# A change to a kernel

A Trainium2 kernel in raw Bass. Each change is traced through the code before it is run; then its result is given, and at the end why.

## The inputs

From the reference program:

~~~python
D_MODEL = 1024
BATCH = 1
SEQ = 512
DEPTH = 2
N_MIXERS = 2
N_A_LAYERS = (DEPTH + 1) // 2
N_B_LAYERS = DEPTH // 2
RMS_EPS = 1e-6
GLA_HEADS = 4
GLA_DK = D_MODEL // 2 // GLA_HEADS
GLA_DV = D_MODEL // GLA_HEADS
GLA_GATE_RANK = 16
GLA_TAU = 16.0
GLA_CHUNK = 64
GLA_IN = 2 * GLA_HEADS * GLA_DK + 2 * GLA_HEADS * GLA_DV + GLA_GATE_RANK
SWA_HEAD_DIM = 64
SWA_Q_HEADS = D_MODEL // SWA_HEAD_DIM
SWA_KV_HEADS = 2
SWA_GROUP = SWA_Q_HEADS // SWA_KV_HEADS
SWA_WINDOW = 128
SWA_BLOCK = 128
ROPE_THETA = 500000.0
ROPE_DIM = SWA_HEAD_DIM // 4
SWA_IN = (SWA_Q_HEADS + 2 * SWA_KV_HEADS) * SWA_HEAD_DIM
PEER_HEADS = 8
PEER_N_KEYS = 128
PEER_N_EXPERTS = PEER_N_KEYS * PEER_N_KEYS
PEER_QDIM = 128
PEER_HALF = PEER_QDIM // 2
PEER_TOPK = 16
PEER_TOKEN_BLOCK = 128
kernel_name = "hybrid_gla_swa_peer_trunk"
_drawn_inputs = setup_inputs
def setup_inputs(seed: int = 0) -> dict:
    key = jax.random.key(seed)
    ks = jax.random.split(key, 20)
    f32 = jnp.float32
    D = D_MODEL
    def w(k, shape, fan_in):
        return jax.random.normal(k, shape, f32) * (fan_in ** -0.5)
    def gain(k, shape):
        return 1.0 + 0.02 * jax.random.normal(k, shape, f32)
    return {
        "x": jax.random.normal(ks[0], (BATCH, SEQ, D), f32),
        "positions": jnp.broadcast_to(jnp.arange(SEQ, dtype=jnp.int32), (BATCH, SEQ)),
        "ln_mix": gain(ks[1], (DEPTH, D)),
        "ln_ffn": gain(ks[2], (DEPTH, D)),
        "gla_w_in": w(ks[3], (N_A_LAYERS, D, GLA_IN), D),
        "gla_w_alpha": w(ks[4], (N_A_LAYERS, GLA_GATE_RANK, GLA_HEADS * GLA_DK), GLA_GATE_RANK),
        "gla_b_alpha": 0.1 * jax.random.normal(ks[5], (N_A_LAYERS, GLA_HEADS * GLA_DK), f32),
        "gla_norm": gain(ks[6], (N_A_LAYERS, GLA_HEADS, GLA_DV)),
        "gla_w_out": w(ks[7], (N_A_LAYERS, GLA_HEADS * GLA_DV, D), GLA_HEADS * GLA_DV),
        "swa_w_in": w(ks[8], (N_B_LAYERS, D, SWA_IN), D),
        "swa_b_in": 0.02 * jax.random.normal(ks[9], (N_B_LAYERS, SWA_IN), f32),
        "swa_q_norm": gain(ks[10], (N_B_LAYERS, SWA_HEAD_DIM)),
        "swa_k_norm": gain(ks[11], (N_B_LAYERS, SWA_HEAD_DIM)),
        "swa_sinks": 0.5 * jax.random.normal(ks[12], (N_B_LAYERS, SWA_Q_HEADS), f32),
        "swa_w_out": w(ks[13], (N_B_LAYERS, SWA_Q_HEADS * SWA_HEAD_DIM, D), SWA_Q_HEADS * SWA_HEAD_DIM),
        "swa_b_out": 0.02 * jax.random.normal(ks[14], (N_B_LAYERS, D), f32),
        "peer_w_q": w(ks[15], (DEPTH, D, PEER_HEADS * PEER_QDIM), D),
        "peer_keys": w(ks[16], (DEPTH, PEER_HEADS, 2, PEER_N_KEYS, PEER_HALF), PEER_HALF),
        "peer_u": w(ks[17], (DEPTH, PEER_N_EXPERTS, D), D),
        "peer_v": w(ks[18], (DEPTH, PEER_N_EXPERTS, D), D),
    }
def setup_inputs(seed=0):
    import zlib
    import numpy as np
    out = dict(_drawn_inputs(seed))
    spreads = {}
    factors = {'ln_ffn': 8.0,
     'gla_norm': 5.104,
     'swa_b_in': 3.134,
     'swa_q_norm': 8.0,
     'swa_k_norm': 8.0,
     'swa_sinks': 148.375,
     'swa_b_out': 3.37,
     'peer_w_q': 3.1,
     'peer_keys': 3.089,
     'peer_u': 3.403,
     'peer_v': 3.084}
    for name, (base, spread) in spreads.items():
        noise = np.random.default_rng([zlib.crc32(name.encode()), seed]).standard_normal(out[name].shape)
        drawn = base * np.exp(spread * noise) if base else spread * noise
        out[name] = __import__('jax').numpy.asarray(drawn.astype(out[name].dtype))
    for name, factor in factors.items():
        out[name] = (out[name] * factor).astype(out[name].dtype)
    return out
~~~

## The kernel

This version passes the check below. Parts that the changes do not touch are left out, as marked.

~~~python
from contextlib import ExitStack
from itertools import chain
import numpy as np
import concourse.bass as bass
from concourse import mybir
F32 = mybir.dt.float32
U32 = mybir.dt.uint32
I32 = mybir.dt.int32
ALU = mybir.AluOpType
ACT = mybir.ActivationFunctionType
AX = mybir.AxisListType.X
P = 128
D = 1024
SEQ = 512
BLOCKS = SEQ // P
KT = D // P
EPS = 1e-6
HEADS_A, DK, DV, CHUNK, RANK, TAU = 4, 128, 256, 64, 16, 16.0
# ... lines 19 to 34 left out
CUTS = 2
CUT = 8 // CUTS
# ... lines 37 to 48 left out
VECTOR = {
# ... lines 50 to 52 left out
    "gla": (
# ... lines 54 to 61 left out
def kind_of(s):
    return "first" if s == 0 else "gla" if s < BLOCKS - 1 else "swa"
# ... lines 64 to 67 left out
AT = {
    "gla": {
        "pe": {"hT": 7, "q0": 12, "q1": 24, "k0": 29, "k1": 38, "v0": 43, "v1": 45, "v2": 49, "v3": 52, "attn": 56,
               "r0": 56, "r1": 56, "r2": 60, "upd": 62, "r3": 62, "o0": 64, "o1": 64, "oT": 69, "out0": 71,
               "out1": 73, "out2": 76, "out3": 79, "h2T": 84, "pq0": 84, "sc0": 86, "pq1": 88, "sc1": 90, "pq2": 94,
               "sc2": 94, "pq3": 105, "sc3": 118},
        "act": {"sq": 6, "var": 8, "hT": 10, "lr": 28, "ln": 45, "decay": 49, "v": 56, "mask": 60, "silu": 66,
                "state1": 68, "osqrt": 68, "oT": 70, "x2": 83, "var2": 84, "h2T": 86, "ev0": 87, "ev1": 92, "ex0": 96,
# ... lines 76 to 83 left out
    "swa": {
        "pe": {"hT": 4, "q0": 13, "q1": 16, "q2": 18, "q3": 22, "kv": 25, "qT": 32, "s0": 34, "s1": 38, "pT0": 42,
               "s2": 42, "o0": 49, "pT1": 51, "s3": 51, "o1": 58, "pT2": 61, "o2": 64, "pT3": 67, "o3": 68, "oT": 70,
               "out0": 75, "out1": 82, "out2": 87, "out3": 87, "h2T": 92, "pq0": 93, "sc0": 95, "pq1": 96, "sc1": 99,
               "pq2": 100, "sc2": 111, "pq3": 112, "sc3": 120},
        "act": {"sq": 3, "var": 5, "hT": 9, "qsq": 27, "qvar": 29, "qT": 34, "p0": 42, "p1": 42, "pT0": 50, "p2": 53,
                "pT1": 53, "p3": 61, "pT2": 62, "pT3": 69, "oT": 76, "x2": 93, "var2": 93, "h2T": 93, "ev0": 96,
# ... lines 91 to 99 left out
    "first": {
        "pe": {"hT": 34, "q0": 37, "q1": 39, "k0": 43, "k1": 46, "v0": 54, "v1": 54, "v2": 60, "v3": 60, "attn": 61,
               "r0": 64, "r1": 66, "r2": 69, "upd": 70, "r3": 72, "o0": 74, "o1": 74, "oT": 76, "out0": 78,
               "out1": 80, "out2": 83, "out3": 86, "h2T": 89, "pq0": 90, "sc0": 90, "pq1": 92, "sc1": 92, "pq2": 96,
               "sc2": 103, "pq3": 104, "sc3": 116},
        "act": {"sq": 27, "var": 34, "hT": 37, "lr": 49, "ln": 54, "decay": 60, "v": 65, "mask": 73, "silu": 76,
                "state1": 77, "osqrt": 77, "oT": 80, "x2": 89, "var2": 89, "h2T": 90, "ev0": 93, "ev1": 96, "ex0": 96,
                "ev2": 99, "ex1": 108, "ev3": 116, "ex2": 123},
        "dve": {"var": 31, "h": 35, "absx": 54, "b": 60, "qd": 63, "mask": 64, "state0": 77, "state1": 78, "o": 79,
                "x2": 90, "var2": 90, "h2": 90, "pick00": 95, "pick01": 95, "pick02": 95, "pick03": 96, "pick04": 96,
                "pick05": 98, "pick06": 98, "pick07": 98, "pick10": 98, "pick11": 104, "pick12": 104, "pick13": 104,
                "pick14": 107, "pick15": 108, "pick16": 109, "pick17": 112, "pick20": 115, "pick21": 115,
                "pick22": 116, "pick23": 117, "pick24": 121, "pick25": 121, "pick26": 125, "pick27": 127},
    },
}
LATE_FROM = {"gla": ((3, 0), 3), "swa": ((3, 0), 3)}
LATE = {
    "pe": {"sc2": 0, "pq3": 0, "sc3": 12},
    "act": {"ex0": 0, "ex1": 0, "ev3": 1, "ex2": 12, "ex3": 26},
    "dve": {"pick00": 0, "pick01": 0, "pick02": 0, "pick03": 0, "pick04": 0, "pick05": 0, "pick06": 0, "pick07": 0,
            "pick10": 1, "pick11": 1, "pick12": 1, "pick13": 1, "pick14": 1, "pick15": 1, "pick16": 2, "pick17": 4,
            "pick20": 6, "pick21": 6, "pick22": 9, "pick23": 12, "pick24": 13, "pick25": 13, "pick26": 14,
            "pick27": 17, "pick30": 21, "pick31": 21, "pick32": 21, "pick33": 23, "pick34": 23, "pick35": 26,
            "pick36": 29, "pick37": 29},
}
def opening(engine):
    return {name: LATE[engine].get(name, name) for name in AT["gla"][engine]}
HEAD_START = {"pe": ["pq", "scores"], "act": ["pq", "gexp"], "dve": ["gshift", "experts"]}
LOWEST = -3.0e38
HIDDEN = -1e30
SELECT = {
    "pe": ["gain", "h2T_a", "h2T"] + [f"{w}{j}" for j in range(PARTS) for w in ("pq", "scores")],
    "act": ["sq2", "sqrt2", "h2T_a", "h2T"] + [f"pq{j}" for j in range(PARTS)],
    "dve": ["x2", "var2", "h2_a", "h2"],
}
CHOSEN = {
    "pe": [],
    "act": [f"gexp{j}" for j in range(PARTS)],
    "dve": [f"{w}{j}" for j in range(PARTS) for w in ("seen", "gshift", "experts")],
}
ATTEND = {
    "pe": ["s0", "s1", "pT0", "s2", "o0", "pT1", "s3", "o1", "pT2", "o2", "pT3", "o3"],
    "act": ["p0", "p1", "pT0", "p2", "pT1", "p3", "pT2", "pT3"],
# ... lines 143 to 149 stand in the diff
        "dve": ["var", "h_a", "h", "absx", "bdiff", "qd", "kf", "attn", "state0", "ovar", "o_a", "o", "state1"]
               + SELECT["dve"],
    },
    "swa": {
        "pe": ["hT_a", "hT", "q", "kv", "qT"] + ATTEND["pe"] + ["oT_a", "oT", "y"] + SELECT["pe"],
        "act": ["sq", "sqrt", "hT_a", "hT", "qsq", "qsqrt", "kprev", "qT"] + ATTEND["act"] + ["den", "oT_a", "oT"]
               + SELECT["act"],
        "dve": ["var", "h_a", "h", "qvar", "v", "qk"] + [f"m{g}" for g in range(4)] + ["o_a", "o"] + SELECT["dve"],
    },
}
class Prep:
    def __init__(self, kind, p):
        self.kind, self.p = kind, p
        self.layer = 0 if kind == "gla" else 1
        self.first = isinstance(p, int) and p == 0
    def value(self, engine, event):
        if event in CHOSEN[engine]:
            names = CHOSEN[engine]
            return self.p * len(names) + (self.layer * BLOCKS * len(names) + names.index(event) + 1
                                          + len(HEAD_START[engine]))
        names = EVENTS[self.kind][engine]
        base = 0 if self.kind == "gla" else BLOCKS * len(EVENTS["gla"][engine])
        return self.p * len(names) + (base + names.index(event) + 1)
    def strips_used(self, n):
        per = [f.count(None) for f in FREED]
        before = 0 if self.layer == 0 else BLOCKS * per[0]
        return self.p * per[self.layer] + (before + FREED[self.layer][:n + 1].count(None))
    def slot_uses(self, n):
        return self.p * STREAMED[self.layer] + (n + 1 + (0 if self.layer == 0 else BLOCKS * STREAMED[0])) - SLOTS
def alone(eng, passed):
    eng.sem_inc(passed, 1)
class Steps:
    def __init__(self, eng, sem, passed):
        self.eng, self.sem, self.passed, self.n = eng, sem, passed, 0
    def restart(self):
        alone(self.eng, self.passed)
        self.eng.sem_clear(self.sem)
        self.n = 0
    def mark(self, ins):
        self.n += 1
# ... lines 190 to 196 left out
def build(nc, x, positions, gain_mix, gain_ffn, strips0, strips1, w_lr, w_alpha, b_alpha, gla_gain,
# ... lines 198 to 201 left out
    with ExitStack() as ctx:
        def sb(name, shape, dt=F32):
            return ctx.enter_context(nc.sbuf_tensor(name, shape, dt))
        def sem(name):
            return ctx.enter_context(nc.semaphore(name))
# ... lines 207 to 215 left out
        resident = sb("resident", [P, RESIDENT, KT, STRIP])
        stream = sb("stream", [P, KT, STRIP])
        arena = sb("arena", [P, 6144])
        xc = sb("xc", [P, D])
        actT = sb("actT", [P, KT, P])
# ... lines 221 to 227 left out
        gmix = sb("gmix", [P, 2, KT])
        wlr = sb("wlr", [P, KT, RANK])
        balpha = sb("balpha", [P, HEADS_A])
        ggla = sb("ggla", [P, KT])
        lrT = sb("lrT", [RANK, P])
# ... lines 233 to 239 left out
        ps = ctx.enter_context(nc.psum_tensor("ps", [P, 6, 512], F32))
# ... lines 241 to 281 left out
        hn = area(5 * D, KT, P)
# ... lines 283 to 287 left out
        walpha = arena[0:RANK, 2048:2560]
# ... lines 289 to 306 left out
        s_qT = area(1152, KT, P)
# ... lines 308 to 334 left out
        def two_banks(a, b):
            return ps[:, a:b + 1, :].rearrange("p a n -> p (a n)")
        def said_by(eng, who, prep, event):
            eng.wait_ge((chosen if event in CHOSEN[who] else said)[who], prep.value(who, event))
        def before(prep):
            if prep.first and prep.layer == 1:
                return Prep("gla", BLOCKS - 1)
            return Prep(prep.kind, prep.p - 1)
        def in_ring(prep, n):
            return prep.first and prep.layer == 0 and RESIDENT <= n < RESIDENT + SLOTS
        def weight(prep, n):
            if n < RESIDENT:
                return resident[:, n]
            if in_ring(prep, n):
                return ring[:, n - RESIDENT, :].rearrange("p (k c) -> p k c", k=KT)
# ... lines 350 to 385 left out
        def _(sp):
# ... lines 387 to 423 left out
            def load_streamed(prep):
# ... lines 425 to 431 left out
                for n in range(STREAMED[prep.layer]):
                    if n == GAIN_AT[prep.layer]:
                        said_by(sp, "pe", prep, "oT")
# ... lines 435 to 440 left out
                    for c in range(CUTS):
# ... lines 442 to 447 left out
                        sp.dma_start(stream[:, c * CUT:(c + 1) * CUT, :].rearrange("p k c -> p (k c)"),
                                     strips[prep.layer][RESIDENT + n, :, c * CUT * STRIP:(c + 1) * CUT * STRIP])\
# ... lines 450 to 461 left out
            load_block(Prep("gla", 0))
            for dst, src in ((gmix[:], gain_mix), (wlr[:], w_lr), (balpha[:], b_alpha)):
                sp.dma_start(dst, src).then_inc(consts_loaded, 16)
            for n in range(RESIDENT):
                load_kept(Prep("gla", 0), n)
# ... lines 467 to 470 left out
            load_streamed(Prep("gla", 0))
            load_block(Prep("gla", 1))
            for s in range(BLOCKS - 2):
                preps(Prep("gla", s + 1), Prep("gla", s + 2))
                close(s, 0)
            preps(Prep("gla", BLOCKS - 1), Prep("swa", 0))
            close(BLOCKS - 2, 0)
            preps(Prep("swa", 0), Prep("swa", 1))
            close(BLOCKS - 1, 0)
            for s in range(BLOCKS, STAGES - 2):
                preps(Prep("swa", s - (BLOCKS - 1)), Prep("swa", s - (BLOCKS - 2)))
                close(s, 1)
            load_streamed(Prep("swa", BLOCKS - 1))
# ... lines 484 to 487 left out
        def _(pool):
# ... lines 489 to 529 left out
            def gathers(s, layer, begin, end):
                for i in range(begin, end):
# ... lines 532 to 535 left out
                    elif SAYS[0].get(RESIDENT + n, "r") not in ("r", "y", "pq0"):
                        said_by(pool, "pe", Prep("gla", 0), SAYS[0][RESIDENT + n])
# ... lines 538 to 543 left out
            for s in range(BLOCKS):
                stage(s, Prep("gla", s), 0)
            for s in range(BLOCKS, STAGES):
                stage(s, Prep("swa", s - BLOCKS), 1)
        @block.vector
        def _(dve):
            step = Steps(dve, own["dve"], passed["dve"])
            def say(prep, event, ins):
                ins.then_inc(said["dve"], 1)
# ... lines 553 to 555 left out
                said_by(dve, "dve", prep, event)
                return v
            def root(prep, n, v, sqrt_event):
                r, t, u = stat[:, 3, 0:n], stat[:, 4, 0:n], stat[:, 5, 0:n]
                said_by(dve, "act", prep, sqrt_event)
                step(dve.reciprocal(r, stat[:, 2, 0:n]))
                step(dve.tensor_tensor(t, r, r, ALU.mult))
                step(dve.tensor_tensor(u, t, v, ALU.mult))
                step(dve.tensor_scalar(t, u, -0.5, 1.5, ALU.mult, ALU.add))
                step(dve.tensor_tensor(v, r, t, ALU.mult))
                return v
            def normed(prep, at):
                yield at["var"]
                said_by(dve, "act", prep, "sq")
                v = variance(prep, 1, 1.0 / D, "var")
                yield at["h"]
                r = root(prep, 1, v, "sqrt")
                h = hn.rearrange("p k t -> p (k t)")
                for b, event in enumerate(("h_a", "h")):
                    half = slice(b * 512, (b + 1) * 512)
                    say(prep, event, dve.tensor_scalar(h[:, half], xc[:, half], r, None, ALU.mult))
            def gla(prep, at):
                step.restart()
                yield from normed(prep, at)
                yield at["absx"]
                said_by(dve, "pe", prep, "alpha")
                for h in range(HEADS_A):
                    step.mark(dve.tensor_scalar(g_b[:, h], ps[:, 5, h * P:(h + 1) * P], balpha[:, h:h + 1], None,
                                                ALU.add))
                step.settle()
                say(prep, "absx", dve.scalar_tensor_tensor(g_t, g_b, -1.0, g_b, ALU.mult, ALU.max))
                yield at["b"]
                said_by(dve, "act", prep, "ln")
                step(dve.scalar_tensor_tensor(g_b, g_b, 0.0, g_t, ALU.min, ALU.subtract))
                for h in range(HEADS_A):
                    step.mark(dve.tensor_tensor_scan(g_t[:, h], scan_keep[:], g_b[:, h], 0.0, ALU.mult, ALU.add))
                step.settle()
                chunks = g_t.rearrange("p h (c t) -> p (h c) t", c=P // CHUNK)
                say(prep, "bdiff", dve.tensor_tensor(
                    g_b.rearrange("p h (c t) -> p (h c) t", c=P // CHUNK),
                    chunks[:, :, CHUNK - 1:CHUNK].to_broadcast([P, HEADS_A * P // CHUNK, CHUNK]), chunks,
                    ALU.subtract))
                yield at["qd"]
                said_by(dve, "act", prep, "decay")
                q, k = ps[:, 2, :].rearrange("p (h t) -> p h t", h=HEADS_A), \
                    ps[:, 3, :].rearrange("p (h t) -> p h t", h=HEADS_A)
                step.mark(dve.scalar_tensor_tensor(g_qd, q, DK ** -0.5, g_eb, ALU.mult, ALU.mult))
                say(prep, "qd", dve.tensor_tensor(g_kinv, k, g_enb, ALU.mult))
                said_by(dve, "dve", prep, "qd")
                step.settle()
                say(prep, "kf", dve.tensor_tensor(g_kf, k, g_ef, ALU.mult))
                step(dve.memset(attnT, 0.0))
                yield at["mask"]
                said_by(dve, "pe", prep, "attn")
                alone(dve, passed["dve"])
                say(prep, "attn", dve.copy_predicated(
                    attnT, causal[:].bitcast(U32).rearrange("p (o t) -> p o t", o=1).to_broadcast([P, HEADS_A, P]),
                    ps[:, 4, :].rearrange("p (h t) -> p h t", h=HEADS_A)))
                yield at["state0"]
                said_by(dve, "pe", prep, "upd")
                last = g_eb.rearrange("p h (c t) -> p h c t", c=2)
                for h in range(HEADS_A):
                    i = dve.scalar_tensor_tensor(state1[:, h], state0[:, h], last[:, h, 0, CHUNK - 1:CHUNK],
                                                 two_banks(0, 1)[:, h * DV:(h + 1) * DV], ALU.mult, ALU.add)
                    if h < HEADS_A - 1:
                        step.mark(i)
                say(prep, "state0", i)
                said_by(dve, "dve", prep, "state0")
                step.settle()
                yield at["state1"]
                said_by(dve, "act", prep, "osq")
                v = variance(prep, HEADS_A, 1.0 / DV, "ovar")
                yield at["o"]
                r = root(prep, HEADS_A, v, "osqrt")
                for h in range(HEADS_A):
                    i = dve.scalar_tensor_tensor(g_o[:, h], two_banks(0, 1)[:, h * DV:(h + 1) * DV], r[:, h:h + 1],
                                                 g_r[:, h], ALU.mult, ALU.mult)
                    if h % 2 == 0:
                        step.mark(i)
                    else:
                        step.settle()
                        say(prep, ("o_a", "o")[h // 2], i)
                said_by(dve, "dve", prep, "o")
                said_by(dve, "pe", prep, "upd1")
                for h in range(HEADS_A):
                    i = dve.scalar_tensor_tensor(state0[:, h], state1[:, h], last[:, h, 1, CHUNK - 1:CHUNK],
                                                 two_banks(4, 5)[:, h * DV:(h + 1) * DV], ALU.mult, ALU.add)
                    if h < HEADS_A - 1:
# ... lines 644 to 648 left out
            def swa(prep, at):
# ... lines 650 to 661 left out
                k = ps[:, 2, 0:HEADS_KV * HD].rearrange("p (h d) -> p h d", h=HEADS_KV)
# ... lines 663 to 667 left out
                say(prep, "v", dve.tensor_copy(vv[:, 1, :], ps[:, 2, HEADS_KV * HD:2 * HEADS_KV * HD]))
# ... lines 669 to 687 left out
                for g in range(4):
# ... lines 689 to 694 left out
                    for par in range(2):
                        for j in range(2):
                            head = 4 * g + par + 2 * j
                            step.mark(dve.tensor_tensor_reduce(
                                s_p[g % 2][:, 2 * par + j], ps[:, par, j * 2 * P:(j + 1) * 2 * P], band[:],
# ... lines 700 to 729 left out
            def select(prep, at):
                yield at["x2"]
                said_by(dve, "pe", prep, "y")
                for b in range(2):
                    i = dve.tensor_tensor(xc[:, b * 512:(b + 1) * 512], xc[:, b * 512:(b + 1) * 512],
                                          ps[:, 4 + b, :], ALU.add)
# ... lines 736 to 746 left out
                for b, event in enumerate(("h2_a", "h2")):
                    half = slice(b * 512, (b + 1) * 512)
                    say(prep, event, dve.scalar_tensor_tensor(h_next[:, half], xc[:, half], r, ps[:, 2 + b, :], ALU.mult,
# ... lines 750 to 767 left out
            def choose(prep, at, part, heads, ahead=False):
# ... lines 769 to 774 left out
                def score(i):
                    h = heads[i % H] % PART
                    return ps[:, (0 if ahead else (4, 0)[part % 2]) + i // H, h * KEYS:(h + 1) * KEYS]
# ... lines 778 to 886 left out
            def preps(prep):
                return (gla if prep.kind == "gla" else swa)(prep, AT[prep.kind]["dve"])
# ... lines 889 to 956 left out
            rest = gla(Prep("gla", 0), opening("dve"))
# ... lines 958 to 964 left out
            stage(0, 0, chain([piece], rest, gla(Prep("gla", 1), AT["first"]["dve"])))
            for s in range(1, BLOCKS - 1):
                stage(s, 0, together(tail(Prep("gla", s)), preps(Prep("gla", s + 1))))
            stage(BLOCKS - 1, 0, together(tail(Prep("gla", BLOCKS - 1)), preps(Prep("swa", 0))))
            for s in range(BLOCKS, STAGES - 1):
                stage(s, 1, together(tail(Prep("swa", s - BLOCKS)), preps(Prep("swa", s - (BLOCKS - 1)))))
            stage(STAGES - 1, 1, tail(Prep("swa", BLOCKS - 1)))
        @block.scalar
        def _(act):
            step = Steps(act, own["act"], passed["act"])
            def say(ins):
                ins.then_inc(said["act"], 1)
# ... lines 977 to 979 left out
            def turned(prep, event, gain=None, bank=0):
                for b, part in enumerate((event + "_a", event)):
                    said_by(act, "pe", prep, part)
                    ks = range(b * CUT, (b + 1) * CUT)
                    if gain is None:
                        say(act.activation(actT[:, ks[0]:ks[-1] + 1, :].rearrange("p k t -> p (k t)"), ps[:, bank + b, :],
                                           ACT.Copy))
                        continue
                    for k in ks:
                        i = act.activation(actT[:, k, :], ps[:, bank + b, (k % CUT) * P:(k % CUT + 1) * P], ACT.Copy,
# ... lines 990 to 994 left out
            def normed(prep, at):
# ... lines 996 to 999 left out
                say(act.activation(actT[:].rearrange("p k t -> p (k t)"), xc[:], ACT.Square,
# ... lines 1001 to 1003 left out
                yield at["hT"]
                turned(prep, "hT", gmix[:, prep.layer])
            def gla(prep, at):
                step.restart()
                yield from normed(prep, at)
                yield at["lr"]
                said_by(act, "pe", prep, "lr")
                say(act.activation(lrT[:], ps[0:RANK, 4, 0:P], ACT.Copy))
# ... lines 1012 to 1030 left out
                said_by(act, "pe", prep, "kfT")
                say(act.activation(g_kft, ps[:, 5, :].rearrange("p (h t) -> p h t", h=HEADS_A), ACT.Copy))
# ... lines 1033 to 1048 left out
                yield at["oT"]
                turned(prep, "oT", ggla, 2)
                yield from select(prep, at)
            def swa(prep, at):
# ... lines 1053 to 1060 left out
                i = act.activation(s_sq[:, HEADS_Q:].rearrange("p h d -> p (h d)"), ps[:, 2, 0:HEADS_KV * HD],
# ... lines 1062 to 1070 left out
                step(act.activation(kT[:, :, P:2 * P], ps[:, 2, 0:HEADS_KV * P].rearrange(
# ... lines 1072 to 1094 left out
                yield at["oT"]
                turned(prep, "oT")
                yield from select(prep, at)
            def select(prep, at):
# ... lines 1099 to 1105 left out
                def turn_out(j):
                    yield at[f"ev{j}"]
                    said_by(act, "pe", prep, f"pq{j}")
                    say(act.activation(pqT[:, PART * j:PART * (j + 1), :], ps[:, 2:4, (j % 2) * P:(j % 2 + 1) * P],
                                       ACT.Copy))
                upto = late_from(prep)[1]
                if prep.first and prep.layer == 0:
                    yield at["ev0"]
                    began_by(act, "pe", "pq")
                    act.activation(pqT[:, 0, :], ps[:, 2, 0:P], ACT.Copy).then_inc(chosen["act"], 1)
                    said_by(act, "pe", prep, "pq0")
                    say(act.activation(pqT[:, 1, :], ps[:, 3, 0:P], ACT.Copy))
# ... lines 1118 to 1144 left out
            def preps(prep):
                return (gla if prep.kind == "gla" else swa)(prep, AT[prep.kind]["act"])
# ... lines 1147 to 1182 left out
            rest = gla(Prep("gla", 0), opening("act"))
# ... lines 1184 to 1191 left out
            stage(0, 0, Prep("gla", 1), chain([piece], rest, gla(Prep("gla", 1), AT["first"]["act"])))
            for s in range(1, BLOCKS - 1):
                stage(s, 0, Prep("gla", s + 1), together(tail(Prep("gla", s)), preps(Prep("gla", s + 1))))
            stage(BLOCKS - 1, 0, Prep("swa", 0), together(tail(Prep("gla", BLOCKS - 1)), preps(Prep("swa", 0))))
            for s in range(BLOCKS, STAGES - 1):
                stage(s, 1, Prep("swa", s - (BLOCKS - 1)),
                      together(tail(Prep("swa", s - BLOCKS)), preps(Prep("swa", s - (BLOCKS - 1)))))
            stage(STAGES - 1, 1, None, tail(Prep("swa", BLOCKS - 1)))
        @block.tensor
        def _(pe):
            def say(ins):
                ins.then_inc(said["pe"], 1)
            def used_up(ins):
                ins.then_inc(strip_used, 1)
            def turn(src, bank=0, ready=None):
                for k in range(KT):
                    if ready and k % CUT == 0:
                        said_by(pe, "dve", ready[0], ready[1] + ("_a", "")[k // CUT])
                    i = pe.transpose(ps[:, bank + k // 4, (k % 4) * P:(k % 4 + 1) * P], src[:, k, :], ident[:])
                    if ready and k % CUT == CUT - 1:
                        say(i)
                if not ready:
                    say(i)
            def stay_awake(prep, count):
                if prep.first and prep.layer == 0:
                    for _ in range(count):
                        pe.transpose(acc[:, 0:P], ident[:], ident[:])
            def strip(prep, n):
                if n < RESIDENT and prep.first:
                    pe.wait_ge(res_loaded[n], 16 * (prep.layer + 1))
                return weight(prep, n)
            def cut_loaded(prep, n, c):
                if in_ring(prep, n):
                    pe.wait_ge(ring_loaded[n - RESIDENT], 16)
                elif n >= RESIDENT:
                    pe.wait_ge(slot_loaded[c], prep.slot_uses(n - RESIDENT) * 16)
            def cut_done(n, c, ins):
                if n >= RESIDENT and c < CUTS - 1:
                    used_up(ins)
            def left(prep, n, bank, side):
# ... lines 1232 to 1239 stand in the diff
                return i
            def query(prep, j):
                n = pq0(prep) + j
                w = strip(prep, n)
                for cut in range(CUTS):
                    cut_loaded(prep, n, cut)
                    if j == 0:
                        said_by(pe, "act", prep, ("h2T_a", "h2T")[cut])
                    for c in range(2):
                        i = query_part(w, j, c, cut)
                    cut_done(n, cut, i)
                return i
            def query_part(w, j, c, cut):
                for k in range(cut * CUT, (cut + 1) * CUT):
                    i = pe.matmul(ps[:, 2 + c, (j % 2) * P:(j % 2 + 1) * P], w[:, k, c * P:(c + 1) * P],
                                  actT[:, k, :], start=(k == 0), stop=(k == KT - 1))
                return i
            def first_head(prep):
                w = strip(prep, pq0(prep))
                for cut in range(CUTS):
                    cut_loaded(prep, pq0(prep), cut)
                    said_by(pe, "act", prep, ("h2T_a", "h2T")[cut])
                    i = query_part(w, 0, 0, cut)
                i.then_inc(chosen["pe"], 1)
                pe.wait_ge(keys_loaded, 16)
                began_by(pe, "act", "pq")
                for half in range(2):
                    rows = slice(half * HALF, (half + 1) * HALF)
                    i = pe.matmul(ps[:, half, 0:KEYS], pqT[rows, 0, :], keysT[rows, 0, :], start=True, stop=True)
                i.then_inc(chosen["pe"], 1)
                for cut in range(CUTS):
                    i = query_part(w, 0, 1, cut)
                    cut_done(pq0(prep), cut, i)
                return i
            def right(prep, n, dst, bias=None, after=None):
                w = strip(prep, n)
                if bias is not None:
                    pe.matmul(dst, ones[0:1, :], bias, start=True, stop=False)
                for k in range(KT):
                    if k % CUT == 0:
                        cut_loaded(prep, n, k // CUT)
                        if after:
                            said_by(pe, "act", prep, after + ("_a", "")[k // CUT])
                    i = pe.matmul(dst, actT[:, k, :], w[:, k, :], start=(k == 0 and bias is None),
                                  stop=(k == KT - 1))
                    if k % CUT == CUT - 1:
                        cut_done(n, k // CUT, i)
                return i
            def normed(prep, at):
                yield at["hT"]
                if not (prep.first and prep.layer == 0):
                    said_by(pe, "dve", before(prep), "seen3")
                turn(hn, 0, (prep, "h"))
# ... lines 1293 to 1315 stand in the diff
                say(i)
                yield at["attn"]
                said_by(pe, "dve", prep, "qd")
                for h in range(HEADS_A):
                    i = pe.matmul(ps[:, 4, h * P:(h + 1) * P], g_kinv[:, h], g_qd[:, h], start=True, stop=True)
                say(i)
                said_by(pe, "dve", prep, "kf")
                for h in range(HEADS_A):
                    i = pe.transpose(ps[:, 5, h * P:(h + 1) * P], g_kf[:, h], ident[:])
                say(i)
                def update(c):
                    rows = slice(c * CHUNK, (c + 1) * CHUNK)
                    for h in range(HEADS_A):
                        m = pe.matmul(two_banks(4 * c, 4 * c + 1)[:, h * DV:(h + 1) * DV],
                                      g_kft[rows, h, :], g_v[rows, h, :], start=True, stop=True)
                    say(m)
                for n in range(4):
                    yield at[f"r{n}"]
                    i = right(prep, 8 + n, two_banks(2, 3)[:, n * STRIP:(n + 1) * STRIP])
                    if 8 + n >= RESIDENT and n < 3:
                        used_up(i)
                    if n == 2:
                        yield at["upd"]
                        said_by(pe, "act", prep, "kf")
                        said_by(pe, "dve", prep, "attn")
                        update(0)
                say(i)
                for h in range(HEADS_A):
                    if h % 2 == 0:
                        yield at[f"o{h // 2}"]
                        said_by(pe, "dve", prep, "state0")
                    o = two_banks(0, 1)[:, h * DV:(h + 1) * DV]
                    pe.matmul(o, attnT[:, h], g_v[:, h], start=True, stop=True)
                    if not prep.first:
                        pe.matmul(o[0:CHUNK], g_qd[:, h, 0:CHUNK], state0[:, h], start=False, stop=True,
                                  skip_group_check=True)
                    i = pe.matmul(o[CHUNK:P], g_qd[:, h, CHUNK:P], state1[:, h], start=False, stop=True,
                                  skip_group_check=True)
                say(i)
                update(1)
                yield at["oT"]
                stay_awake(prep, 24)
                turn(g_o.rearrange("p h (a t) -> p (h a) t", t=P), 2, (prep, "o"))
                yield from select(prep, at)
            def swa(prep, at):
                yield from normed(prep, at)
                for n in range(4):
# ... lines 1363 to 1365 left out
                    i = right(prep, n, two_banks(0, 1)[:, n * STRIP:(n + 1) * STRIP],
                              bias_q[:, n * STRIP:(n + 1) * STRIP], None if n else "hT")
                say(i)
                yield at["kv"]
                say(right(prep, 4, ps[:, 2, 0:STRIP], bias_kv))
                yield at["qT"]
                said_by(pe, "dve", prep, "qk")
                for h in range(HEADS_KV):
                    pe.transpose(ps[:, 2, h * P:(h + 1) * P], s_kdup[:, h].rearrange("p a d -> p (a d)"), ident[:])
                turn(s_qk[:, 0:HEADS_Q].rearrange("p (k a) d -> p k (a d)", a=2))
                def score(g):
# ... lines 1377 to 1380 left out
                    for j in range(2):
                        for par in range(2):
                            i = pe.matmul(ps[:, par, j * 2 * P:(j + 1) * 2 * P],
# ... lines 1384 to 1386 left out
                def turn_p(g):
# ... lines 1388 to 1391 left out
                    for j in range(4):
                        for b in range(2):
                            m = 2 * j + b
                            i = pe.transpose(ps[:, 2 + m // 4, (m % 4) * P:(m % 4 + 1) * P],
                                             s_p[g % 2][:, j, b * P:(b + 1) * P], ident[:])
                    say(i)
                def weigh(g):
                    yield at[f"o{g}"]
                    said_by(pe, "act", prep, f"pT{g}")
                    for par in range(2):
                        for j in range(2):
                            h = 4 * g + 2 * j + par
                            for b in range(2):
                                i = pe.matmul(two_banks(4, 5)[:, h * HD:(h + 1) * HD],
                                              s_pT[g % 2][:, 2 * (2 * par + j) + b, :],
                                              vv[:, b, (g // 2) * HD:(g // 2 + 1) * HD],
                                              start=(b == 0), stop=(b == 1))
                    say(i)
                for event in ATTEND["pe"]:
                    yield from {"s": score, "pT": turn_p, "o": weigh}[event[:-1]](int(event[-1]))
                yield at["oT"]
                turn(s_o.rearrange("p (k a) d -> p k (a d)", a=2), 0, (prep, "o"))
                yield from select(prep, at)
            def spread_gain(prep):
                pe.wait_ge(gain_loaded, (prep.p + prep.layer * BLOCKS) * 16 + 16)
                for b in range(2):
                    i = pe.matmul(ps[:, 2 + b, :], ones[0:1, :], ffn_gain[:, b * 512:(b + 1) * 512], start=True,
                                  stop=True)
                say(i)
            def select(prep, at):
                n0 = out0(prep)
                for n in range(4):
                    yield at[f"out{n}"]
                    if n == 0 and prep.layer == 0:
                        said_by(pe, "dve", prep, "state1")
                    bias = bias_out[:, n * STRIP:(n + 1) * STRIP] if prep.layer else None
                    if prep.layer and n == 0:
                        pe.wait_ge(bias_loaded, prep.p * 16 + 16)
                    i = right(prep, n0 + n, two_banks(4, 5)[:, n * STRIP:(n + 1) * STRIP], bias, None if n else "oT")
                    if n0 + n >= RESIDENT and n < 3:
                        used_up(i)
# ... lines 1433 to 1441 stand in the diff
                    say(first_head(prep) if ahead else query(prep, j))
                    yield at[f"sc{j}"]
                    if j == 0:
                        pe.wait_ge(keys_loaded, (prep.p + prep.layer * BLOCKS) * 16 + 16)
                    said_by(pe, "act", prep, f"pq{j}")
                    if j == 1 and prep.first and prep.layer == 0:
                        began_by(pe, "dve", "gshift")
                    if j >= 2:
                        said_by(pe, "dve", prep, f"seen{j - 2}")
                    for half in range(2):
                        rows = slice(half * HALF, (half + 1) * HALF)
                        for h in range(1 if ahead else 0, PART):
                            i = pe.matmul(ps[:, (4, 0)[j % 2] + half, h * KEYS:(h + 1) * KEYS],
                                          pqT[rows, PART * j + h, :], keysT[rows, PART * j + h, :], start=True,
                                          stop=True)
                    say(i)
            def preps(prep):
                return (gla if prep.kind == "gla" else swa)(prep, AT[prep.kind]["pe"])
            def serve(s, layer):
                tensor = TENSOR[kind_of(s)]
                def part(r, picks):
                    if r == FOLD_AT and picks[0] == 0:
                        fold(s, VECTOR[kind_of(s)])
                    for i in picks:
                        if i not in tensor[r]:
                            continue
                        n = pick_number(s, r, i)
                        slot, turn = n % SLOTS, TURN_OF[n]
                        pe.wait_ge(diag_ready, turn + 1)
                        for b in range(2):
                            m = pe.matmul(acc[:, b * 512:(b + 1) * 512], diag[:, turn % 4, :],
                                          ring[:, slot, D + b * 512:D + (b + 1) * 512],
                                          start=(r == 0 and i == tensor[0][0]), stop=True, skip_group_check=True)
                        m.then_inc(used[slot], 1)
                return part
            def fold(s, vector):
                last = max(r for r in range(ROUNDS) if vector[r])
                released(pe, pick_number(s, last, vector[last][-1]))
                for b in range(2):
                    m = pe.matmul(acc[:, b * 512:(b + 1) * 512], ident[:], side[:, b * 512:(b + 1) * 512],
                                  start=False, stop=True, skip_group_check=True)
                m.then_inc(side_folded, 1)
            def stage(s, layer, pieces):
# ... lines 1485 to 1491 stand in the diff
            for piece in rest:
                if piece in LATE["pe"].values():
                    break
            stage(0, 0, chain([piece], rest, gla(Prep("gla", 1), AT["first"]["pe"])))
            for s in range(1, BLOCKS - 1):
                stage(s, 0, preps(Prep("gla", s + 1)))
            stage(BLOCKS - 1, 0, preps(Prep("swa", 0)))
            for s in range(BLOCKS, STAGES - 1):
                stage(s, 1, preps(Prep("swa", s - (BLOCKS - 1))))
            stage(STAGES - 1, 1, ())
def in_strips(w):
    n = w.shape[1] // STRIP
    return w.reshape(KT, P, n, STRIP).transpose(2, 1, 0, 3).reshape(n, P, KT * STRIP)
def kernel(x, positions, ln_mix, ln_ffn, gla_w_in, gla_w_alpha, gla_b_alpha, gla_norm, gla_w_out, swa_w_in, swa_b_in,
           swa_q_norm, swa_k_norm, swa_sinks, swa_w_out, swa_b_out, peer_w_q, peer_keys, peer_u, peer_v):
    from concourse import bacc
    from concourse.bass_utils import run_bass_kernel_spmd
    a = {k: np.asarray(v) for k, v in dict(
        x=x, positions=positions, ln_mix=ln_mix, ln_ffn=ln_ffn, w_in=gla_w_in, w_alpha=gla_w_alpha,
        b_alpha=gla_b_alpha, norm=gla_norm, w_out=gla_w_out, sw_in=swa_w_in, sb_in=swa_b_in, qn=swa_q_norm,
        kn=swa_k_norm, sinks=swa_sinks, sw_out=swa_w_out, sb_out=swa_b_out, wq=peer_w_q, keys=peer_keys,
        u=peer_u, v=peer_v).items()}
    wide = HEADS_A * (2 * DK + 2 * DV)
    keys = a["keys"].transpose(0, 2, 4, 1, 3).reshape(2, P, HEADS_P, KEYS)
    arrays = {
        "in_x": a["x"][0],
        "in_positions": a["positions"][0].reshape(BLOCKS, P).T,
        "in_gain_mix": a["ln_mix"].reshape(2, KT, P).transpose(2, 0, 1),
        "in_gain_ffn": a["ln_ffn"],
        "in_strips0": np.concatenate([in_strips(w) for w in (a["w_in"][0][:, :wide], a["w_out"][0], a["wq"][0])]),
        "in_strips1": np.concatenate([in_strips(w) for w in (a["sw_in"][0], a["sw_out"][0], a["wq"][1])]),
        "in_w_lr": a["w_in"][0][:, wide:].reshape(KT, P, RANK).transpose(1, 0, 2),
        "in_w_alpha": a["w_alpha"][0],
        "in_b_alpha": a["b_alpha"][0].reshape(HEADS_A, DK).T,
        "in_gla_gain": a["norm"][0].reshape(KT, P).T,
        "in_b_in": a["sb_in"],
        "in_b_out": a["sb_out"],
        "in_qk_gain": np.concatenate([a["qn"], a["kn"]], axis=1),
        "in_sinks": a["sinks"],
        "in_keys0": keys[0],
# ... lines 1532 to 1543 left out
~~~

## The check

Each version is built for the chip and then run in the instruction-level simulator with its race detector on. The run must end, and the outputs must be finite and agree with the reference within bounds. A version can fail by a data race, a semaphore race, a deadlock, NaN or inf, wrong values, a read of memory that it has not written, or a refusal by the build. The simulator fills memory that was never written with NaN and refuses most reads of bytes that still belong to an earlier tile.

## Change 1, to the kernel above

~~~diff
--- before.py
+++ after.py
@@ -143,7 +143,7 @@
 }
 EVENTS = {
     "gla": {
-        "pe": ["hT_a", "hT", "q", "lr", "k", "alpha", "v", "attn", "kfT", "upd", "r", "o", "upd1", "oT_a", "oT", "y"]
+        "pe": ["hT_a", "hT", "lr", "q", "alpha", "k", "v", "attn", "kfT", "upd", "r", "o", "upd1", "oT_a", "oT", "y"]
               + SELECT["pe"],
         "act": ["sq", "sqrt", "hT_a", "hT", "lr", "exp", "ln", "decay", "v", "kf", "silu", "osq", "osqrt", "oT_a", "oT"]
                + SELECT["act"],
@@ -1232,8 +1232,6 @@
                 w = strip(prep, n)
                 for c in range(2):
                     for k in range(KT):
-                        if n == 0 and c == 0 and k % CUT == 0:
-                            said_by(pe, "act", prep, ("hT_a", "hT")[k // CUT])
                         i = pe.matmul(ps[:, bank, (2 * side + c) * P:(2 * side + c + 1) * P],
                                       w[:, k, c * P:(c + 1) * P], actT[:, k, :], start=(k == 0),
                                       stop=(k == KT - 1))
@@ -1293,23 +1291,24 @@
             def gla(prep, at):
                 yield from normed(prep, at)
                 yield at["q0"]
-                stay_awake(prep, 4)
+                for k in range(KT):
+                    if k % CUT == 0:
+                        said_by(pe, "act", prep, ("hT_a", "hT")[k // CUT])
+                    i = pe.matmul(ps[0:RANK, 4, 0:P], wlr[:, k, :], actT[:, k, :], start=(k == 0), stop=(k == KT - 1))
+                say(i)
                 left(prep, 0, 2, 0)
                 yield at["q1"]
                 say(left(prep, 1, 2, 1))
-                for k in range(KT):
-                    i = pe.matmul(ps[0:RANK, 4, 0:P], wlr[:, k, :], actT[:, k, :], start=(k == 0), stop=(k == KT - 1))
-                say(i)
                 yield at["k0"]
-                left(prep, 2, 3, 0)
-                yield at["k1"]
-                say(left(prep, 3, 3, 1))
                 said_by(pe, "act", prep, "lr")
                 pe.wait_ge(small_loaded, (prep.p + prep.layer * BLOCKS) * 16 + 16)
                 for h in range(HEADS_A):
                     i = pe.matmul(ps[:, 5, h * P:(h + 1) * P], walpha[:, h * DK:(h + 1) * DK], lrT[:], start=True,
                                   stop=True)
                 say(i)
+                left(prep, 2, 3, 0)
+                yield at["k1"]
+                say(left(prep, 3, 3, 1))
                 for n in range(4):
                     yield at[f"v{n}"]
                     i = right(prep, 4 + n, two_banks(0, 1)[:, n * STRIP:(n + 1) * STRIP])
@@ -1433,9 +1432,8 @@
                 say(i)
                 spread_gain(prep)
                 yield at["h2T"]
-                stay_awake(prep, 10)
+                stay_awake(prep, 24)
                 turn(h_next.rearrange("p (k t) -> p k t", k=KT), 0, (prep, "h2"))
-                stay_awake(prep, 4)
                 for j in range(PARTS):
                     yield at[f"pq{j}"]
                     ahead = prep.first and prep.layer == 0 and j == 0
@@ -1485,7 +1483,7 @@
                 pe.wait_ge(acc_taken, s * 2 + 1)
                 beside(serve(s, layer), pieces)
             pe.wait_ge(consts_made, 2)
-            stay_awake(Prep("gla", 0), 26)
+            stay_awake(Prep("gla", 0), 46)
             pe.wait_ge(consts_made, N_CONST_MADE)
             pe.wait_ge(consts_loaded, 16 * N_CONST_LOADS)
             rest = gla(Prep("gla", 0), opening("pe"))
~~~

### Trace

1. Hunks in order.
 - `EVENTS["gla"]["pe"]`: `q, lr, k, alpha` becomes `lr, q, alpha, k`; the values on `said["pe"]` shift, the count does not.
 - `left`: the `hT_a`/`hT` waits go.
 - `gla` on the tensor engine: the `lr` matmuls (bank 4) and those waits move ahead of q (bank 2); the alpha matmuls (bank 5) move ahead of k (bank 3); `stay_awake(prep, 4)` goes.
 - `select`: `stay_awake` 10 then 4 becomes 24 before the `h2` turn.
 - Start: `stay_awake` 26 becomes 46.

2. Do the `say` calls match the list? The code says hT_a, hT, then `lr` after its loop, `q` after `left(prep, 1, 2, 1)`, `alpha` after the four-head loop, and `k` after `left(prep, 3, 3, 1)`. For `Prep("gla", 0)` these are values 3, 4, 5, 6, where they were q=3, lr=4, k=5, alpha=6. `value` uses `names.index`, so waiters by name follow. The counts agree.

3. Is `actT` read too early without the waits in `left`? The lr loop waits `hT_a` at k=0 and `hT` at k=4, before its matmuls on those halves. Strips 0 to 3 come later on the same queue, so every `left` read follows both waits. Closed by `said_by(pe, "act", prep, ("hT_a", "hT")[k // CUT])`.

4. Are `wlr` and bank 4 ready for the earlier lr? `consts_loaded` is awaited before `rest` is created. Bank 4 last held the even-part scores of the preceding block; `normed` waits its `seen3` before the turn, and `seen2` precedes `seen3` in `CHOSEN["dve"]`. The lr output is 16 partitions by 128 columns, in one bank. No fault is found here.

5. Alpha reads `lrT` after `said_by(pe, "act", prep, "lr")` and `walpha` after `small_loaded`; both waits moved with it. Bank 5 is read by the vector engine after `alpha`, while k writes bank 3, so those two do not meet in one bank. The later kfT write to bank 5 follows `qd`, which follows absx on the vector engine.

6. Who reads q and k, and which wait covers them? On the vector engine: `said_by(dve, "act", prep, "decay")`, then `g_qd` from `ps[:, 2, :]`, then `dve.tensor_tensor(g_kinv, k, g_enb, ALU.mult)` and later `g_kf`, both from `ps[:, 3, :]`. No wait on pe `k` stands there. The last pe wait before it is `said_by(dve, "pe", prep, "alpha")` at absx.
 Before the change, alpha had value 6 and k value 5 on one counter, raised by matmuls that the Trainium skill's TensorE page says complete in program order. So alpha implied k, and absx, ln, bdiff, decay carried that on.

7. After the change alpha is value 5 and k value 6. With `said["pe"]` at 5, the vector engine may do absx, the scalar engine exp and ln, the vector engine bdiff, the scalar engine decay; then k is read. Nothing printed in that chain needs value 6. Meanwhile the tensor engine still owes 2 strips × 2 column halves × 8 k-tiles = 32 matmuls into bank 3. The bank 3 write and the `g_kinv` read are unordered. q is still safe: value 4 precedes 5.
 The Trainium skill's PSUM page makes a tensor write against a vector read of one bank and quadrant a collision.

8. Could a left-out line supply the order? The scalar engine's exp to decay body is left out. The printed `EVENTS` puts its `v` after `decay`, so its own value-building step for v comes too late. A wait on pe `k` there cannot be excluded, but the hunks add none and the old order needed none.

9. Does the earlier wait on lr stall? In "first", `k0` is 43 and the scalar `lr` is 49, where alpha formerly followed `k1` at 46. The tensor engine now waits six beats ahead instead of three, while `serve` uses `diag[:, turn % 4, :]`. A cycle is possible if the beats between need more than four diag turns; `beside`, `TENSOR` and the diag producer are left out, so this stays open. It arises in stage 0, after block 0 has already met step 7.

10. Are the extra awake transposes harmful? They write `acc[:, 0:P]` only for the first layer-0 block, before `stage(0, ...)` starts the serving matmuls, and `ident` is covered by `consts_made` at 2 as in the call it lengthens. Only counts change; removing the four before q removes no wait.

11. Weighing: the lost ordering of k in bank 3 holds from the first gla block, on any schedule, since no printed wait stands between. The possible stall of step 9 comes later and is unproven. The forecast is a data race between the k matmuls and the vector engine's `g_kinv` read.

Verdict before the run: it fails with a data race (chance of passing: 13 in 100).

### Result

The version failed with a data race.

~~~text
PsumBankConflict: PSUM bank conflict (core 0): DVE READ(ps) and the earlier PE WRITE(ps) both use PSUM bank 5, partitions 0-31, and nothing orders them: the earlier instruction is PE instruction #130 and engine DVE is only synchronized with PE instructions through #98.
Prior Instruction I-19324 :  PE Matmult out=[dt.float32@ps_set+1920:[[3072, 128], [1, 128]]] in=[dt.float32@actT_set+896:[[1024, 128], [1, 128]], dt.float32@resident_set+8064:[[18432, 128], [1, 128]]] start_tensor_calc=False stop_tensor_calc=True tile_size=(128, 128) tile_position=(0, 0)  update:S[pe_said]++1
Current Instruction I-5699 : DVE TensorTensor out=[dt.float32@arena_set+5120:[[6144, 128], [1, 512]]] in=[dt.float32@ps_set+1536:[[3072, 128], [1, 512]], dt.float32@arena_set+2560:[[6144, 128], [1, 512]]] op=AluOpType.mult  update:S[dve_said]++1
~~~

## Trying a fix

Step 7 found it: PE #130 is the `say` matmul ending `k` (`ps_set+1920`), and the DVE read at `ps_set+1536` is `g_kinv`; #98 is alpha's end, 32 matmuls earlier. DVE needs its own wait on `k`, also covering `g_kf`; alpha stays ahead.

~~~diff
--- before.py
+++ after.py
@@ -598,4 +598,5 @@
                 yield at["qd"]
                 said_by(dve, "act", prep, "decay")
+                said_by(dve, "pe", prep, "k")
                 q, k = ps[:, 2, :].rearrange("p (h t) -> p h t", h=HEADS_A), \
                     ps[:, 3, :].rearrange("p (h t) -> p h t", h=HEADS_A)
~~~

The wait counts the increment of PE #130 itself, so both vector reads of k follow every write of k. No tensor step before `k` needs `qd`, so the wait itself closes no cycle, and no counter changes. The remaining risk is step 9: in "first" the tensor engine at `k0` 43 waits for the scalar `lr` at 49, with four diag places. That part rests on left-out lines and could still deadlock. Chance of passing: 77 in 100.

The patched version passed the check.

The run confirms that the wait on `k` orders the reads and that step 9's stall does not occur in the simulator; the patched version was not run on a chip. The patch cures the fault. Placed before `g_qd`, which reads only q, it gives up a possible overlap of that instruction with the k matmuls; placed after it, the wait would still cover `g_kinv` and `g_kf`. The longer `stay_awake` counts were not tested alone.

## Why change 1 failed

The rule is the Trainium skill's PSUM page: a TensorE write and a VectorE read of one bank and quadrant at once raise `PSUM_COLLISION`, and the hardware does not arbitrate. A chip would be exposed whenever the two overlap; a read before k finishes would also give wrong data. Before the change the wait on `alpha` protected the reads of k, because k came first on a queue that completes matmuls in order.

The trace in hindsight. Steps 6 and 7 decided it and hold. Step 8 left open a wait on k in the scalar engine's omitted body; the message settles that none gives the vector engine the order. Step 9's possible stall rested on omitted `beside`, `TENSOR` and diag code. The patched version keeps the same early lr wait and ended, so that stall does not occur under the simulator.

To carry over. When producers on one in-order queue are swapped under a shared counter, list each reader that was covered only because a later event implied an earlier one, and check that some wait before its read still implies the event it really needs, be it a wait on that event or on one that follows it.
